# A change to a kernel

A Trainium2 kernel in raw Bass. Each change is traced through the code before it is run; then its result is given, and at the end why.

## The inputs

From the reference program:

~~~python
D_MODEL = 1024
BATCH = 1
SEQ = 128
DEPTH = 2
DEC_BATCH = 1
DEC_SEQ = 256
PAST_LEN = 128
GRID_W = 64
N_EVEN = (DEPTH + 1) // 2
N_ODD = DEPTH // 2
H_A = 4
DK_A = 128
DV_A = D_MODEL // 2 // H_A
F_A = H_A * DK_A
CHUNK = 64
H_B = 8
KV_B = 2
G_B = H_B // KV_B
HD_B = D_MODEL // 2 // H_B
WINDOW = 128
QBLK = 128
H_C = 8
HD_C = D_MODEL // (2 * H_C)
D_FF = 4 * D_MODEL
ROPE_BASE = 10000.0
EPS = 1e-6
D_MIX = D_MODEL
EVEN_SIZES = (F_A, F_A, F_A, H_A * DV_A, H_A * DV_A, H_B * HD_B, KV_B * HD_B, KV_B * HD_B)
EVEN_COLS = 3 * F_A + 2 * H_A * DV_A + (H_B + 2 * KV_B) * HD_B
ODD_W = H_C * 2 * HD_C
ODD_COLS = 3 * ODD_W
kernel_name = "hybrid_dit_hgrn2_swa_diffattn_step"
F32 = jnp.float32
_drawn_inputs = setup_inputs
def setup_inputs(seed: int = 0) -> dict:
    key = jax.random.key(seed)
    ks = jax.random.split(key, 27)
    D = D_MODEL
    def nrm(k, shape, scale=1.0):
        return scale * jax.random.normal(k, shape, F32)
    return {
        'x_prompt': nrm(ks[0], (BATCH, SEQ, D)),
        'x_sample': nrm(ks[1], (DEC_BATCH, DEC_SEQ, D)),
        'cache_k_swa': nrm(ks[2], (DEC_BATCH, N_EVEN, PAST_LEN, KV_B, HD_B)),
        'cache_v_swa': nrm(ks[3], (DEC_BATCH, N_EVEN, PAST_LEN, KV_B, HD_B)),
        'state_hgrn': nrm(ks[4], (DEC_BATCH, N_EVEN, 2, H_A, DK_A, DV_A), 0.5),
        'cache_k_diff': nrm(ks[5], (DEC_BATCH, N_ODD, PAST_LEN, H_C, 2, HD_C)),
        'cache_v_diff': nrm(ks[6], (DEC_BATCH, N_ODD, PAST_LEN, H_C, 2 * HD_C)),
        'c': nrm(ks[7], (DEC_BATCH, D)),
        'c_ctx': nrm(ks[8], (D,)),
        'norm_w': 1.0 + nrm(ks[9], (DEPTH, 2, D), 0.02),
        'w_ada': nrm(ks[10], (DEPTH, D, 6 * D), 0.5 * D ** -0.5),
        'b_ada': nrm(ks[11], (DEPTH, 6 * D), 0.01),
        'w_in_even': nrm(ks[12], (N_EVEN, D, EVEN_COLS), D ** -0.5),
        'w_out_even': nrm(ks[13], (N_EVEN, D_MIX, D), D_MIX ** -0.5),
        'hgrn_lb_logits': nrm(ks[14], (N_EVEN, 2, F_A), 0.5),
        'hgrn_norm_w': 1.0 + nrm(ks[15], (N_EVEN, DV_A), 0.02),
        'swa_qnorm_w': 1.0 + nrm(ks[16], (N_EVEN, HD_B), 0.02),
        'swa_knorm_w': 1.0 + nrm(ks[17], (N_EVEN, HD_B), 0.02),
        'swa_sink': nrm(ks[18], (N_EVEN, H_B), 0.5),
        'w_in_odd': nrm(ks[19], (N_ODD, D, ODD_COLS), D ** -0.5),
        'w_out_odd': nrm(ks[20], (N_ODD, ODD_W, D), ODD_W ** -0.5),
        'diff_qnorm_w': 1.0 + nrm(ks[21], (N_ODD, HD_C), 0.02),
        'diff_knorm_w': 1.0 + nrm(ks[22], (N_ODD, HD_C), 0.02),
        'diff_lambda_p': nrm(ks[23], (N_ODD, 4, HD_C), 0.1),
        'diff_subln_w': 1.0 + nrm(ks[24], (N_ODD, 2 * HD_C), 0.02),
        'w_mlp1': nrm(ks[25], (DEPTH, D, D_FF), D ** -0.5),
        'w_mlp2': nrm(ks[26], (DEPTH, D_FF, D), D_FF ** -0.5),
    }
def setup_inputs(seed=0):
    import zlib
    import numpy as np
    out = dict(_drawn_inputs(seed))
    spreads = {}
    factors = {'cache_k_swa': 5.718,
     'cache_v_swa': 4.376,
     'state_hgrn': 8.0,
     'hgrn_norm_w': 8.0,
     'swa_qnorm_w': 8.0,
     'swa_knorm_w': 2.908,
     'swa_sink': 8.0,
     'diff_qnorm_w': 8.0,
     'diff_knorm_w': 3.52,
     'diff_subln_w': 32.994,
     'cache_k_diff': 8.0,
     'cache_v_diff': 8.0}
    for name, (base, spread) in spreads.items():
        noise = np.random.default_rng([zlib.crc32(name.encode()), seed]).standard_normal(out[name].shape)
        drawn = base * np.exp(spread * noise) if base else spread * noise
        out[name] = jnp.asarray(drawn.astype(out[name].dtype))
    for name, factor in factors.items():
        out[name] = (out[name] * factor).astype(out[name].dtype)
    return out
~~~

## The kernel

This version passes the check below. Parts that the changes do not touch are left out, as marked.

~~~python
import math
from contextlib import ExitStack
import numpy as np
import concourse.bass as bass
from concourse import mybir
F32 = mybir.dt.float32
F32R = mybir.dt.float32r
BF16 = mybir.dt.bfloat16
U8 = mybir.dt.uint8
I32 = mybir.dt.int32
ALU = mybir.AluOpType
ACT = mybir.ActivationFunctionType
# ... lines 13 to 15 left out
KT = D // P
NTOK = 384
# ... lines 18 to 28 left out
U_EVEN, U_OUT_E, U_MLP0, U_ODD, U_OUT_O, U_MLP1 = 0, 13, 17, 49, 61, 65
# ... lines 30 to 36 left out
STREAM += [("u", _u) for _u in range(15, U_ODD + 2)]
for _i in range(12):
    STREAM += [("a", 36 + _i), ("u", U_ODD + 2 + _i)]
STREAM += [("u", _u) for _u in range(U_ODD + 14, N_UNITS)]
# ... lines 41 to 55 left out
def psum_uses():
    sc, tb, ob = [], ["vecs0", "vecs1"], []
    sc.append("norm0")
    for k in range(KT):
        tb += [f"x{k}", f"ada{k}"]
        ob.append(f"ada{k}")
    def swa(s):
        if s >= 2:
            tb.extend([f"swaP{s - 2}.0", f"swaP{s - 2}.1"])
            ob.append(f"swaO{s - 2}")
        if s < N_SWA:
            sc.append(f"swa{s}")
    def even_jobs(jobs):
        for name in jobs:
            kind, i = job(name)
            if kind == "hg":
                sc.append(name)
            elif kind == "tq":
                tb.extend([f"tq{j}" for j in range(4)])
            elif kind == "tk":
                tb.append("tk")
            elif kind == "tile":
                sc.append("att8")
                tb.extend(["kf_turned", "kb_turned"])
                ob.extend(["state_f", "state_b"])
            elif kind == "swa":
                swa(i)
# ... lines 83 to 90 stand in the diff
        if a < 36:
            ob.append(f"ada{a}")
    for n, name in enumerate(EVEN_TAIL):
        even_jobs([name])
        tail_ada(TAIL_ADA + n)
    for h in range(H_A):
        ob.append(f"hgO{h}")
        if h:
            tb.append(f"hgN{h - 1}")
        tail_ada(33 + h)
    tb.append("hgN3")
    sc.append("norm1")
    sc.append("norm2")
    def diff(s):
        if s >= 3 and s % 3 == 2:
            tb.append(f"dN{(s - 3) // 3}")
        if 2 <= s < N_DIFF + 2:
            tb.append(f"dP{s - 2}")
        if s < N_DIFF:
            sc.append(f"d{s}")
        if s >= 2 and (s - 2) % 3 == 2:
# ... lines 112 to 122 stand in the diff
def odd_slots(u, half):
    if u == 12:
        return list(range(18, N_DIFF + 3)) if half == 0 else []
# ... lines 126 to 134 stand in the diff
def step_backbone_kernel(nc, t):
    ctx = ExitStack()
    with ctx:
        def sb(name, shape, dt=F32):
            return ctx.enter_context(nc.sbuf_tensor(name, shape, dt))
        def sem(name):
            return ctx.enter_context(nc.semaphore(name))
        xT = sb("xT", [P, KT, NTOK])
        opH = sb("opH", [P, KT, NTOK], F32R)
        opL = sb("opL", [P, KT, NTOK], F32R)
        raw = sb("raw", [P, RAW, KT, UC])
        wH = sb("wH", [P, 2, KT, UC], F32R)
        wL = sb("wL", [P, 2, KT, UC], F32R)
        nbuf = sb("nbuf", [P, 2, NTOK])
        rstd = sb("rstd", [P, NTOK])
        ident = sb("ident", [P, P])
        ones = sb("ones", [P, P])
        vecs = sb("vecs", [P, P + 26])
        cst = sb("cst", [P, KT, 32])
        mods = sb("mods", [P, 2, 48, 2])
        scale1 = sb("scale1", [P, 4, KT, 2])
        adarow = sb("adarow", [P, UC])
# ... lines 157 to 211 left out
        TB = ctx.enter_context(nc.psum_tensor("TB", [P, 512], F32))
# ... lines 213 to 242 left out
        w_high, w_split, gemm_done = sem("w_high"), sem("w_split"), sem("gemm_done")
        g_free = [sem(f"g_free{i}") for i in range(2)]
        sc_full, sc_free = sem("sc_full"), sem("sc_free")
        tb_full, tb_free = sem("tb_full"), sem("tb_free")
# ... lines 247 to 266 left out
        def _(sp):
            def load(src, pos, wait=None):
                if wait is not None:
                    sp.wait_ge(*wait)
                elif pos >= RAW:
# ... lines 272 to 274 left out
                    elif n < 36:
                        sp.wait_ge(ob_free, OB_USE[f"ada{n}"] + 1)
                    else:
                        sp.wait_ge(tb_free, TB_USE[f"adaM{n}"] + 1)
# ... lines 279 to 298 left out
            for pos, (kind, n) in enumerate(STREAM[:POS["u", U_MLP0]]):
                if kind == "a":
                    load_ada(n)
                elif n < 13:
# ... lines 303 to 322 left out
            for pos in range(POS["u", U_ODD], POS["u", U_MLP1]):
                kind, n = STREAM[pos]
                if kind == "a":
                    load_ada(n)
                elif n < U_OUT_O:
                    load(unit_cols(t["w_in_odd"][0], ODD_COLS[n - U_ODD]), pos)
                else:
                    load(unit_cols(t["w_out_odd"][0], (n - U_OUT_O) * UC), pos)
            sp.wait_ge(tb_free, TB_USE["adaM47"] + 1)
            with sp.Fori(0, 4) as g:
                for i in range(8):
                    load(mlp_unit(1, i, g), POS["u", U_MLP1] + i, (w_split, U_MLP1 + i - 3 + 8 * g))
            for k0, k1 in ((0, 6), (6, 8)):
                sp.wait_ge(tb_free, TB_USE[f"y{k1 - 1}"] + 1)
                cols = slice(P * k0, P * k1)
                sp.dma_start(t["y_prompt"][0][:, cols], yout[:, 0, cols]).then_inc(out_dma, 16)
                sp.dma_start(t["y_sample"][0].rearrange("(a p) d -> p a d", p=P)[:, :, cols],
                             yout[:, 1:3, cols]).then_inc(out_dma, 16)
            sp.wait_ge(out_dma, 16 * 8)
            sp.wait_ge(kd_out, 16 * 4)
        @block.tensor
        def _(pe):
            def take(buf, name):
                uses, free = {"sc": (SC_USE, sc_free), "tb": (TB_USE, tb_free), "ob": (OB_USE, ob_free)}[buf]
                if uses[name]:
# ... lines 348 to 354 stand in the diff
                    pe.wait_ge(w_split, u + 1 + 8 * g)
                    if u >= 2:
                        pe.wait_ge(g_free[s], u // 2 + 4 * g)
                mm = None
                for n in range(4 * half, 4 * half + 4):
                    k = order[n]
                    if ready is not None:
                        ready(n)
                    first, last = n == 0, n == KT - 1
                    passes = ((wH, mH), (wH, mL), (wL, mH))
                    if form == "fm":
                        for m in range(2):
                            for q, (w, a) in enumerate(passes):
                                mm = pe.matmul(G[:, s, 512 * m:512 * m + NTOK], w[:, s, k, P * m:P * m + P],
                                               a[:, k, :], start=first and q == 0, stop=last and q == 2)
                    else:
                        for tt in range(TT):
                            for q, (w, a) in enumerate(passes):
# ... lines 373 to 380 stand in the diff
                pe.wait_ge(raw_in[pos % RAW], 16 * (pos // RAW + 1))
                take(buf, f"{name}{a}")
                for k in range(KT):
                    j = k % 4
                    mm = pe.matmul(out[32 * j:32 * j + 32, 0:UC], cst[:, k, :], raw[:, pos % RAW, k, :],
                                   start=k < 4, stop=k >= 4, skip_group_check=True, tile_position=(0, 32 * j))
                mm.then_inc(done, 1)
            def ada_turn(a):
                if a < 36:
                    pe.wait_ge(ob_free, OB_USE[f"ada{a}"] + 1)
                take("tb", f"ada{a}")
# ... lines 392 to 397 stand in the diff
                pe.wait_ge(sq_set, KT * n + k + 1)
                mm = pe.matmul(SC[:, 0:NTOK], ones[:, :], nbuf[:, k % 2, :], start=k == 0, stop=k == KT - 1)
                mm.then_inc(sc_full if k == KT - 1 else sq_used, 1)
            def last_norm_sums(n):
                norm_sum(n, KT - 2)
                norm_sum(n, KT - 1)
            pe.wait_ge(vec_in, 16 * 7)
            pe.wait_ge(const_in, 16)
            turn(TB[:, 0:P], vrow0[:, :]).then_inc(tb_full, 1)
            take("tb", "vecs1")
            turn(TB[:, 0:26], vrow1[:, :], 26).then_inc(tb_full, 1)
            pe.wait_ge(x_in, 32)
            pe.wait_ge(ones_set, 1)
            for k in range(KT):
                take("tb", f"x{k}")
                for tt in range(TT):
                    mm = turn(TB[:, P * tt:P * tt + P], xin[:, tt, P * k:P * k + P])
                mm.then_inc(tb_full, 1)
                if k == 0:
                    pe.wait_ge(cst_set, 1)
                ada_mm(k)
                if k:
                    norm_sum(0, k - 1)
                ada_turn(k)
            norm_sum(0, KT - 1)
            def op_ready(n_before):
                return lambda n: pe.wait_ge(op_set, n_before + n + 1)
# ... lines 425 to 435 left out
            def swa_turn(b, hh):
# ... lines 437 to 439 left out
                for kt in range((hi - lo) // P):
                    mm = turn(TB[:, P * kt:P * kt + P], swa_probs(b)[:, hh, P * kt:P * kt + P])
                mm.then_inc(tb_full, 1)
            def swa(s):
                if s >= 2:
                    swa_turn(s - 2, 0)
                if s < N_SWA:
# ... lines 447 to 449 left out
                    pe.wait_ge(tb_free, TB_USE["tk"] + 1)
# ... lines 451 to 460 left out
                if s >= 2:
# ... lines 462 to 469 left out
                    for hh in range(2):
                        pe.wait_ge(tb_free, TB_USE[f"swaP{b}.{hh}"] + 1)
# ... lines 472 to 475 left out
            def turn_q():
                pe.wait_ge(rope_set, 2)
                for j in range(4):
                    take("tb", f"tq{j}")
                    for tt in range(TT):
                        mm = turn(TB[:, P * tt:P * tt + P], qout[:, tt, P * j:P * j + P])
                    mm.then_inc(tb_full, 1)
            def turn_k():
# ... lines 484 to 486 left out
                for tt in range(TT):
                    turn(TB[:, P * tt:P * tt + P], kout[:, tt, :])
                turn(TB[:, NTOK:512], swaK[:, :]).then_inc(tb_full, 1)
# ... lines 490 to 492 left out
            def tile():
# ... lines 494 to 501 left out
                for d, name in enumerate(("kf_turned", "kb_turned")):
                    take("tb", name)
                    for h in range(H_A):
                        mm = turn(TB[:, P * h:P * h + P], hseg(Ek, d, h, 0))
                    mm.then_inc(tb_full, 1)
                for d, name in enumerate(("state_f", "state_b")):
                    take("ob", name)
                    pe.wait_ge(tb_free, TB_USE[("kf_turned", "kb_turned")[d]] + 1)
                    for h in range(H_A):
                        mm = pe.matmul(OB[:, P * h:P * h + P], kk[:, 1, 4 * d + h, :], vtok[:, 0, P * h:P * h + P],
                                       start=True, stop=True, skip_group_check=True)
                    mm.then_inc(ob_full, 1)
            def even_jobs(jobs):
                for name in jobs:
                    kind, i = job(name)
                    if kind == "hg":
                        hg(i)
                    elif kind == "swa":
                        swa(i)
                    elif kind == "tq":
                        turn_q()
                    elif kind == "tk":
                        turn_k()
                    elif kind == "tile":
                        tile()
# ... lines 527 to 537 stand in the diff
                if a < 36:
                    ada_mm(a)
            SWA_FIRST = [4, 5, 6, 7, 0, 1, 2, 3]
            def out_half(u, half):
                gemm_half(u, half, "fm", (opH, opL), op_ready(KT) if u == 13 else None, SWA_FIRST)
            for n, name in enumerate(EVEN_TAIL):
                even_jobs([name])
                tail_ada(TAIL_ADA + n)
                if name == "pre":
                    out_half(13, 0)
            pe.wait_ge(sc_free, SC_USE["att8"] + 1)
            pe.wait_ge(s0_set, 1)
            def v_of(tt, h):
                return vtok[:, tt, P * h:P * h + P]
            def hg_norm(h):
                take("tb", f"hgN{h}")
                pe.wait_ge(ob_free, OB_USE[f"hgO{h}"] + 1)
                pe.matmul(TB[:, 0:NTOK], ones[:, :], nbuf[:, h % 2, :], start=True, stop=True).then_inc(tb_full, 1)
            S0s = X[:, 0, 0:8, 0:P]
            for h in range(H_A):
                take("ob", f"hgO{h}")
                sums = [[(v_of(0, h), att[:, 3 * h, :])],
# ... lines 560 to 582 left out
            def mlp_group(base, g, n_op, finish=None):
                for i in range(8):
                    ready = None
                    if i == 0:
                        ready = op_ready(n_op)
                    if i == 4:
                        done = 16 if base == U_MLP1 else 0
                        ready = lambda n: pe.wait_ge(hid_set, done + 4 * g + n // 2 + 1) if n % 2 == 0 else None
                    for half in range(2):
                        gemm_half(base + i, half, "fm", (opH, opL) if i < 4 else (hidH, hidL), ready, g=g)
                        if finish is not None and i > 4:
                            finish(2 * (i - 5) + half)
            with pe.Fori(0, 3) as g:
                mlp_group(U_MLP0, g, 2 * KT)
            mlp_group(U_MLP0, 3, 2 * KT, lambda k: norm_sum(2, k))
            last_norm_sums(2)
            def diff(s):
                if s >= 3 and s % 3 == 2:
                    h = (s - 3) // 3
                    take("tb", f"dN{h}")
                    pe.wait_ge(ob_free, OB_USE[f"dO{h}"] + 1)
                    pe.matmul(TB[:, 0:NTOK], ones[:, :], nbuf[:, h % 2, :], start=True,
                              stop=True).then_inc(tb_full, 1)
                if 2 <= s < N_DIFF + 2:
                    b = s - 2
                    lo, hi = keys_of(b % 3)
                    take("tb", f"dP{b}")
                    pe.wait_ge(dw_set, b + 1)
                    for kt in range((hi - lo) // P):
                        mm = turn(TB[:, P * kt:P * kt + P], DW[:, b % 2, P * kt:P * kt + P])
                    mm.then_inc(tb_full, 1)
                if s < N_DIFF:
# ... lines 615 to 621 stand in the diff
                    mm.then_inc(sc_full, 1)
                if 2 <= s < N_DIFF + 2:
                    b = s - 2
                    h, ti = b // 3, b % 3
                    if ti == 0:
                        take("ob", f"dO{h}")
                        pe.wait_ge(g_free[(U_ODD + 3 * (h // 2) + 2) % 2], (U_ODD + 3 * (h // 2) + 2) // 2 + 1)
                    pe.wait_ge(tb_free, TB_USE[f"dP{b}"] + 1)
                    vals = [dv[:, 0, P * h:P * h + P]] if ti == 0 else \
                        [dv[:, 1, P * h:P * h + P], dv[:, 2, P * h:P * h + P], dvc[:, P * h:P * h + P]]
                    for n, v in enumerate(vals):
                        mm = pe.matmul(OB[:, P * ti:P * ti + P], v, DPT[:, P * n:P * n + P], start=n == 0,
                                       stop=n == len(vals) - 1, skip_group_check=True)
                    if ti == 2:
                        mm.then_inc(ob_full, 1)
            def turns(u, half):
                for name in odd_turns(u, half):
                    take("tb", name)
                    if name.startswith("kc"):
                        pe.wait_ge(odd_in, 16 * 3)
                        for h in range(4):
# ... lines 643 to 664 stand in the diff
                    u = ODD_OUT_SLOTS.index(s)
                    gemm_half(U_OUT_O + u, 0, "fm", (opH, opL), op_ready(4 * KT) if u == 0 else None)
            for u in range(4):
                for half in range(2):
                    if half == 1 or u > 1:
                        gemm_half(U_OUT_O + u, half, "fm", (opH, opL), op_ready(4 * KT) if u == 0 else None)
                    if u and half == 0:
                        norm_sum(3, 2 * u - 2)
                        norm_sum(3, 2 * u - 1)
            last_norm_sums(3)
            with pe.Fori(0, 3) as g:
                mlp_group(U_MLP1, g, 5 * KT)
            def turn_y(k):
                u = N_UNITS - 4 + k // 2
                take("tb", f"y{k}")
                pe.wait_ge(g_free[u % 2], u // 2 + 1)
                for tt in range(TT):
                    mm = turn(TB[:, P * tt:P * tt + P], xT[:, k, P * tt:P * tt + P])
                mm.then_inc(tb_full, 1)
            mlp_group(U_MLP1, 3, 5 * KT, turn_y)
            turn_y(KT - 2)
            turn_y(KT - 1)
        @block.scalar
        def _(act):
# ... lines 689 to 693 left out
            def full(buf, name):
                uses, filled = {"sc": (SC_USE, sc_full), "tb": (TB_USE, tb_full), "ob": (OB_USE, ob_full)}[buf]
                act.wait_ge(filled, uses[name] + 1)
            def unit_out(u, n_cols):
                act.wait_ge(gemm_done, u + 1)
                g = G[:, u % 2, :]
                return g.rearrange("p (m n) -> p m n", m=2)[:, :, 0:NTOK] if n_cols == "fm" else g[:, 0:3 * UC]
            def split_high(u, pos, g=0):
                act.wait_ge(raw_in[pos % RAW], 16 * (pos // RAW + 1) + 16 * (8 // RAW) * g)
                if u >= 2:
                    act.wait_ge(gemm_done, u - 1 + 8 * g)
# ... lines 705 to 708 left out
            def ada_copy(a):
                if a < 36:
                    full("ob", f"ada{a}")
                    act.activation(adarow[:, :], OB[:, 0:UC], ACT.Copy).then_inc(ob_free, 1)
                else:
                    full("tb", f"adaM{a}")
                    act.activation(adarow[:, :], TB[:, 0:UC], ACT.Copy).then_inc(tb_free, 1)
# ... lines 716 to 728 left out
            def shift(n):
                part = SH1 if n % 2 == 0 else SH2
                for k in range(KT):
                    act.wait_ge(scaled_set, KT * n + k + 1)
                    for c, (a, b) in enumerate(((0, P), (P, NTOK))):
                        ins = act.activation(opH[:, k, a:b], nbuf[:, k % 2, a:b], ACT.Identity,
# ... lines 735 to 738 left out
            act.activation(vecs[:, 0:P], TB[:, 0:P], ACT.Copy).then_inc(tb_free, 1)
            full("tb", "vecs1")
            act.activation(vecs[:, P:P + 26], TB[:, 0:26], ACT.Copy).then_inc(tb_free, 1)
            act.wait_ge(tb_free, 2)
# ... lines 743 to 746 left out
            for k in range(KT):
                full("tb", f"x{k}")
                act.activation(xT[:, k, :], TB[:, 0:NTOK], ACT.Copy).then_inc(tb_free, 1)
                act.wait_ge(tb_free, TB_USE[f"x{k}"] + 1)
# ... lines 751 to 753 left out
                ada_copy(k)
# ... lines 755 to 771 left out
            def silu_part(dst, u):
                settle(act.activation(dst.rearrange("p (m n) -> p m n", m=2), unit_out(u, "fm"), ACT.Exp, scale=-1.0))
                settle(act.activation(dst, dst, ACT.Ln, bias=ones[:, 0:1]))
                act.activation(dst, dst, ACT.Exp, scale=-1.0).then_inc(silu_sig, 1)
# ... lines 776 to 784 left out
            def swa(s):
                if s >= 2:
                    b = s - 2
                    nk = P if b // 4 == 0 else NTOK
                    for hh in range(2):
                        full("tb", f"swaP{b}.{hh}")
                        act.activation(PT[:, NTOK * hh:NTOK * hh + nk], TB[:, 0:nk], ACT.Copy).then_inc(tb_free, 1)
# ... lines 792 to 815 left out
            def tile():
                full("sc", "att8")
                act.activation(kk[:, 0, 0:8, :].rearrange("p a b -> p (a b)"), SC[:, :], ACT.Copy).then_inc(sc_free, 1)
                for d, name in enumerate(("kf_turned", "kb_turned")):
                    full("tb", name)
                    act.activation(kk[:, 1, 4 * d:4 * d + 4, :].rearrange("p a b -> p (a b)"), TB[:, :],
                                   ACT.Copy).then_inc(tb_free, 1)
# ... lines 823 to 829 left out
            def even_jobs(jobs):
                for n, name in enumerate(jobs):
# ... lines 832 to 834 left out
                    elif kind == "swa":
# ... lines 836 to 838 left out
                    elif kind == "tq":
                        for j in range(4):
                            full("tb", f"tq{j}")
                            act.activation(qT[:, j, :], TB[:, 0:NTOK], ACT.Copy).then_inc(tb_free, 1)
                    elif kind == "tk":
                        full("tb", "tk")
                        act.activation(kT[:, :], TB[:, :], ACT.Copy).then_inc(tb_free, 1)
                        act.dma_start(t["new_k_swa"][0, 0].rearrange("s n d -> s (n d)"), kout[:, 0, :]).then_inc(out_dma, 16)
                        act.dma_start(t["new_v_swa"][0, 0].rearrange("s n d -> s (n d)"), vout[:, 0, :]).then_inc(out_dma, 16)
                    elif kind == "pre":
                        tile_exps()
                    elif kind == "tile":
                        tile()
            def head_read(name, dst, sq):
                full("ob", name)
                act.activation(dst, OB[:, 0:NTOK], ACT.Copy)
                act.activation(sq, OB[:, 0:NTOK], ACT.Square).then_inc(ob_free, 1)
            def head_rstd(name, n):
# ... lines 857 to 859 left out
                act.activation(rstd[:, :], TB[:, 0:NTOK], ACT.Ln, bias=epsc[:, :], scale=1.0 / P).then_inc(tb_free, 1)
                act.wait_ge(tb_free, TB_USE[name] + 1)
                act.activation(rstd[:, :], rstd[:, :], ACT.Exp, scale=-0.5).then_inc(ro_rstd, 1)
            for u in range(13):
                ada_copy(8 + u)
# ... lines 865 to 869 left out
                elif u in Q_A:
                    silu_part(hq[:, 6 * (u - 4):6 * (u - 4) + 6, :].rearrange("p a b -> p (a b)"), u)
                elif u in GATE:
# ... lines 873 to 875 left out
                elif u in V_A:
                    i = u - V_A[0]
                    act.activation(vtok[:, :, UC * i:UC * i + UC], unit_out(u, "tok").rearrange("p (a b) -> p a b", a=TT),
                                   ACT.Copy).then_inc(g_free[u % 2], 1)
                elif u in Q_SWA:
                    act.activation(swa_sq(u), unit_out(u, "tok"), ACT.Square)
                    act.activation(swa_raw(u), unit_out(u, "tok"), ACT.Copy).then_inc(g_free[u % 2], 1)
                else:
                    act.wait_ge(rope_set, 1)
                    g3 = unit_out(u, "tok").rearrange("p (a b) -> p a b", a=TT)
# ... lines 886 to 894 left out
            for n, name in enumerate(EVEN_TAIL):
                even_jobs([name])
                ada_copy(TAIL_ADA + n)
                if name == "swa13":
                    act.wait_ge(ob_free, OB_USE[f"swaO{N_SWA - 1}"] + 1)
                    for k in range(4):
                        act.activation(opH[:, 4 + k, :], obuf[:, k, :], ACT.Copy).then_inc(oph_set, 1)
            for h in range(H_A + 1):
# ... lines 903 to 906 left out
                if h < 3:
                    ada_copy(33 + h)
            for h in range(H_A):
                act.wait_ge(ro_set, h + 1)
                act.activation(opH[:, h, :], hq[:, 3 * h:3 * h + 3, :].rearrange("p a b -> p (a b)"),
                               ACT.Copy).then_inc(oph_set, 1)
            for u in range(13, 17):
                act.wait_ge(gemm_done, u + 1)
# ... lines 915 to 919 left out
            def mlp_group(base, g, pos, n_hid, last, turned_out=None, finish=None):
                for i in range(8):
# ... lines 922 to 926 left out
                    if i < 4:
                        act.wait_ge(gemm_done, u + 1 + 8 * g)
# ... lines 929 to 937 left out
                    if i <= 5 or (i == 6 and not last):
# ... lines 939 to 951 left out
            split(U_ODD + 1)
            act.wait_ge(lamr_set, 1)
            act.activation(lam2, lam2, ACT.Exp).then_inc(lam_exp, 1)
            def diff(s):
# ... lines 956 to 958 left out
                if 2 <= s < N_DIFF + 2:
                    b = s - 2
                    nk = P if b % 3 == 0 else NTOK
                    full("tb", f"dP{b}")
                    act.activation(DPT[:, 0:nk], TB[:, 0:nk], ACT.Copy).then_inc(tb_free, 1)
                if s >= 2 and (s - 2) % 3 == 2:
                    h = (s - 2) // 3
                    head_read(f"dO{h}", doT[:, h, :], nbuf[:, h % 2, :])
                if s < N_DIFF:
                    nk = P if s % 3 == 0 else NTOK
                    act.wait_ge(dnegm_set, s + 1)
                    if s >= 2:
                        act.wait_ge(dw_set, s - 1)
                    for c in range(2):
                        ins = act.activation(DP[:, s % 2, c, 0:nk], SC[:, 512 * c:512 * c + nk], ACT.Exp,
                                             bias=negm[:, c:c + 1], scale=HD ** -0.5,
                                             accum_out=dssum[:, s % 2, c:c + 1])
                    ins.then_inc(sc_free, 1)
            def turned(u, half):
                for name in odd_turns(u, half):
                    full("tb", name)
                    if name.startswith("kc"):
                        n = int(name[2])
                        act.activation(dkT[:, 4 * n:4 * n + 4, NTOK:512], TB[:, :].rearrange("p (a b) -> p a b", a=4),
# ... lines 983 to 995 stand in the diff
                    if j:
                        act.wait_ge(rope_set, 3 + 2 * j + part - 1)
                    act.activation(dsq[:, part, :], g, ACT.Square)
                    act.activation(draw[:, part, :], g, ACT.Copy).then_inc(g_free[(U_ODD + u) % 2], 1)
# ... lines 1000 to 1012 stand in the diff
                act.wait_ge(ro_set, H_A + h + 1)
                act.activation(opH[:, h, :], doT[:, h, :], ACT.Copy).then_inc(oph_set, 1)
            for s in odd_slots(12, 0):
                if s in (19, 20):
                    head_high(2 * (s - 19))
                    head_high(2 * (s - 19) + 1)
                diff(s)
            for h in range(4, H_C):
                head_high(h)
            for u in range(4):
                act.wait_ge(gemm_done, U_OUT_O + u + 1)
                if u < 3:
                    split(U_OUT_O + u + 2)
                squares(3, U_OUT_O + u, 2 * u)
            norm_rstd(3)
            shift(3)
            act.wait_ge(out_dma, 16 * 4)
            act.wait_ge(kd_out, 16 * 4)
            with act.Fori(0, 3) as g:
                mlp_group(U_MLP1, g, b1, 16, False)
            def copy_y(k):
                full("tb", f"y{k}")
                act.activation(yout[:, :, P * k:P * k + P], TB[:, 0:NTOK].rearrange("p (a b) -> p a b", a=TT),
                               ACT.Copy).then_inc(tb_free, 1)
# ... lines 1037 to 1040 left out
        def _(dve):
# ... lines 1042 to 1046 left out
            def full(buf, name):
                uses, filled = {"sc": (SC_USE, sc_full), "tb": (TB_USE, tb_full)}[buf]
# ... lines 1049 to 1054 left out
            def ada(a):
                layer, j = a // ADA_COLS, 2 * (a % ADA_COLS)
                full("tb", f"ada{a}")
                if a:
                    dve.wait_ge(mods_set, a)
                src = TB[:, 0:UC].rearrange("p (i g c) -> p i c g", i=2, g=4)[:, :, 0:2, :]
                dve.tensor_reduce(adat, src, AX.X, ALU.add).then_inc(tb_free, 1)
                dve.wait_ge(tb_free, TB_USE[f"ada{a}"] + 1)
                b = bada[:, layer, j:j + 2].rearrange("p (i o) -> p i o", o=1).broadcast_to([P, 2, 2])
                dve.tensor_tensor(mods[:, layer, j:j + 2, :], adat, b, ALU.add).then_inc(mods_set, 1)
# ... lines 1065 to 1070 left out
            def modulate(n, n_op):
# ... lines 1072 to 1074 left out
                for k in range(KT + 1):
# ... lines 1076 to 1082 left out
                    if k:
# ... lines 1084 to 1086 left out
                        for c, (a, b) in enumerate(spans):
                            ins = dve.scalar_tensor_tensor(opL[:, q, a:b], nbuf[:, q % 2, a:b],
                                                           mods[:, n // 2, KT * part + q, c:c + 1],
                                                           opH[:, q, a:b].bitcast(F32), ALU.add, ALU.subtract)
                        ins.then_inc(op_set, 1)
            def residual(u, gate, layer, tile0, g=0):
                dve.wait_ge(gemm_done, u + 1 + 8 * g)
# ... lines 1094 to 1113 left out
            for a in range(8):
                if a == 6:
                    split_low(0)
                ada(a)
# ... lines 1118 to 1135 left out
            def silu_mul(dst, u, n, scale):
                dve.wait_ge(silu_sig, n)
                g = G[:, u % 2, :].rearrange("p (m n) -> p m n", m=2)[:, :, 0:NTOK]
                d = dst.rearrange("p (m n) -> p m n", m=2)
# ... lines 1140 to 1175 left out
            def swa(s):
                if 1 <= s < N_SWA + 1:
# ... lines 1178 to 1180 left out
                    if b >= 2:
                        dve.wait_ge(tb_full, TB_USE[f"swaP{b - 2}.1"] + 1)
# ... lines 1183 to 1209 left out
            def even_jobs(jobs, then=lambda: None):
                steps_done = []
                for name in jobs:
                    kind, i = job(name)
                    if kind == "hg":
                        hg_pick(i)
                        steps_done.append(i)
                    elif kind == "swa":
                        swa(i)
                    elif kind == "pre":
                        tile()
                then()
                for i in steps_done:
                    hg_muls(i + 1)
            def low_part(k, src, n_oph):
                dve.wait_ge(oph_set, n_oph)
                dve.tensor_tensor(opL[:, k, :], src, opH[:, k, :].bitcast(F32), ALU.subtract).then_inc(op_set, 1)
            for u in range(13):
                even_jobs(EVEN_SIDE.get((u, 0), []))
                if u in (1, 2, 3, 4):
                    scans(u - 1)
                def unit_work():
                    if u in Z_F + Z_B:
                        forget(u)
                    elif u in Q_A:
                        silu_mul(hq[:, 6 * (u - 4):6 * (u - 4) + 6, :].rearrange("p a b -> p (a b)"), u, u - 3,
                                 P ** -0.5)
                    elif u in GATE:
                        i = u - GATE[0]
                        silu_mul(qout[:, :, :].rearrange("p a b -> p (a b)")[:, 768 * i:768 * i + 768], u, 3 + i, 1.0)
# ... lines 1240 to 1246 stand in the diff
                    count = 12 if u in Q_SWA else 6
                    qk_scale(swa_raw(u)[:, 0:HD * count], u - 5, count)
                if u == 5:
                    hg_muls(0)
            for n, name in enumerate(EVEN_TAIL):
                even_jobs([name])
                if n:
                    ada(TAIL_ADA + n - 1)
                if name == "swa13":
                    for k in range(4):
                        low_part(4 + k, obuf[:, k, :], KT + k + 1)
            def head_scale(n, x, w, gate):
                dve.wait_ge(ro_rstd, n + 1)
                if gate is None:
                    dve.scalar_tensor_tensor(x, x, w, rstd[:, :], ALU.mult, ALU.mult).then_inc(ro_set, 1)
                else:
                    settle(dve.scalar_tensor_tensor(x, x, w, rstd[:, :], ALU.mult, ALU.mult))
                    dve.tensor_tensor(x, x, gate, ALU.mult).then_inc(ro_set, 1)
            gate_all = qout[:, :, :].rearrange("p a b -> p (a b)")
            dve.wait_ge(g_free[1], 6)
            dve.wait_ge(g_free[0], 7)
            for h in range(H_A):
                ada(32 + h)
# ... lines 1270 to 1280 left out
            def mlp_group(layer, base, g, pos, n_hid, last):
                for i in range(8):
# ... lines 1283 to 1293 left out
                    if i <= 5 or (i == 6 and not last):
# ... lines 1295 to 1302 left out
            split_low(U_ODD + 1)
# ... lines 1304 to 1309 left out
            def diff(s):
                if 1 <= s < N_DIFF + 1:
                    b = s - 1
                    nk = P if b % 3 == 0 else NTOK
                    dve.wait_ge(sc_free, SC_USE[f"d{b}"] + 1)
                    if b >= 2:
                        dve.wait_ge(tb_full, TB_USE[f"dP{b - 2}"] + 1)
                    dp, dw, r = DP[:, b % 2, :, 0:nk], DW[:, b % 2, 0:nk], drden[:, b % 2, :]
                    settle(dve.reciprocal(r, dssum[:, b % 2, :]))
                    settle(dve.tensor_tensor(r[:, 1:2], r[:, 1:2], lam, ALU.mult))
                    settle(dve.tensor_scalar(dw, dp[:, 1, :], r[:, 1:2], None, ALU.mult))
                    dve.scalar_tensor_tensor(dw, dp[:, 0, :], r[:, 0:1], dw, ALU.mult,
                                             ALU.add).then_inc(dw_set, 1)
                if s < N_DIFF:
                    nk = P if s % 3 == 0 else NTOK
                    full("sc", f"d{s}")
                    settle(dve.tensor_reduce(mx, SC[:, :].rearrange("p (a b) -> p a b", a=2)[:, :, 0:nk], AX.X, ALU.max))
                    if s:
                        dve.wait_ge(sc_free, SC_USE[f"d{s - 1}"] + 1)
                    dve.tensor_scalar(negm, mx, -HD ** -0.5, None, ALU.mult).then_inc(dnegm_set, 1)
                if s >= 3 and s % 3 == 2:
                    h = (s - 3) // 3
                    head_scale(H_A + h, doT[:, h, :], subs, None)
            for u in range(12):
# ... lines 1334 to 1346 stand in the diff
            for s in odd_slots(12, 0):
                if s in (19, 20):
                    for h in (2 * (s - 19), 2 * (s - 19) + 1):
                        low_part(h, doT[:, h, :], 4 * KT + h + 1)
                diff(s)
            for h in range(4, H_C):
                low_part(h, doT[:, h, :], 4 * KT + h + 1)
            for u in range(4):
                residual(U_OUT_O + u, G1, 1, 2 * u)
                if u < 3:
                    split_low(U_OUT_O + u + 2)
            scales(3, 48)
            modulate(3, 5 * KT)
            with dve.Fori(0, 3) as g:
                mlp_group(1, U_MLP1, g, b1, 16, False)
            mlp_group(1, U_MLP1 + 24, 0, b1 + 24, 28, True)
        @block.gpsimd
        def _(pool):
            steps = [0]
            def settle(ins):
                steps[0] += 1
                ins.then_inc(pool_step, 1)
# ... lines 1369 to 1373 left out
            def tables(dst, w0):
                for n in range(2):
                    for cs in range(2):
                        w = wrow[:, w0 + n:w0 + n + 1, :].broadcast_to([P, 2, HD])
                        ins = pool.tensor_tensor(dst[:, n, cs, :, :], trig[:, cs, :, :], w, ALU.mult)
                return ins
            settle(tables(ropeE, 0))
            pool.wait_ge(tb_full, TB_USE[f"x{KT - 1}"] + 1)
# ... lines 1382 to 1460 left out
            for name in EVEN_TAIL:
# ... lines 1462 to 1464 left out
                elif kind == "pre":
# ... lines 1466 to 1485 left out
            for j in range(4):
                for part in range(2):
                    pool.wait_ge(xr_set, 3 + 2 * j + part + 1)
                    if j:
                        pool.wait_ge(tb_full, TB_USE[f"t{3 * (j - 1) + part}.1"] + 1)
# ... lines 1491 to 1527 left out
    half = HD // 2
# ... lines 1529 to 1553 left out
~~~

## The check

Each version is built for the chip and then run in the instruction-level simulator with its race detector on. The run must end, and the outputs must be finite and agree with the reference within bounds. A version can fail by a data race, a semaphore race, a deadlock, NaN or inf, wrong values, a read of memory that it has not written, or a refusal by the build. The simulator fills memory that was never written with NaN and refuses most reads of bytes that still belong to an earlier tile. The race detector takes semaphore waits and drains, with what follows from them, as order. Queue order serves between TensorE's matmuls and transposes, except in the row-tile case below; on another engine it does not order a compute instruction's write after an earlier compute instruction's read, whatever the distance. It also counts as data races, when nothing orders them, two engines on one PSUM bank and 32-partition quadrant, reads included; two matmuls from different row tiles of one tiling mode into one bank and quadrant; and two Pool instructions in which different Q7 cores both read or both write the same 16 partitions, the cores being counted from each operand's start partition. A wait on an engine's compute instruction covers its earlier compute instructions. Most reads of SBUF or PSUM bytes last written under another tensor's name are refused, padding included.

## Change 1, to the kernel above

~~~diff
--- before.py
+++ after.py
@@ -83,8 +83,8 @@
     for u in range(13):
         ob.append(f"ada{8 + u}")
         even_jobs(EVEN_SIDE.get((u, 0), []))
+        tb.append(f"ada{8 + u}")
         even_jobs(EVEN_SIDE.get((u, 1), []))
-        tb.append(f"ada{8 + u}")
     def tail_ada(a):
         if a > TAIL_ADA:
             tb.append(f"ada{a - 1}")
@@ -112,11 +112,14 @@
             ob.append(f"dO{(s - 2) // 3}")
     for u in range(13):
         for half in range(2):
-            tb.extend(odd_turns(u, half))
+            if u < 12:
+                tb.extend(odd_turns(u, half))
+            elif half == 0:
+                tb.extend(odd_turns(u, 0) + odd_turns(u, 1))
+            if u < 12:
+                tb.append(f"ada{36 + u}" if half else f"adaM{36 + u}")
             for s in odd_slots(u, half):
                 diff(s)
-            if u < 12:
-                tb.append(f"ada{36 + u}" if half else f"adaM{36 + u}")
     sc.append("norm3")
     tb.extend([f"y{k}" for k in range(KT)])
     return [{name: n for n, name in enumerate(uses)} for uses in (sc, tb, ob)]
@@ -126,9 +129,9 @@
     j = u // 3
     return [] if j == 0 else [6 * (j - 1) + 2 * (u % 3) + half]
 def odd_turns(u, half):
-    if half:
-        return ["kc0", "kc1"] if u == 1 else []
-    return [f"t{u - 2}.0", f"t{u - 2}.1"] if u >= 2 and (u - 2) % 3 < 2 else []
+    if u == 1:
+        return [f"kc{half}"]
+    return [f"t{u - 2}.{half}"] if u >= 2 and (u - 2) % 3 < 2 else []
 SC_USE, TB_USE, OB_USE = psum_uses()
 def followed_by_swa(jobs, n):
     return n + 1 < len(jobs) and jobs[n + 1].startswith("swa")
@@ -348,7 +351,7 @@
                     pe.wait_ge(free, uses[name])
             def turn(out, src, n=P):
                 return pe.transpose(out, src, ident[0:n, 0:n])
-            def gemm_half(u, half, form, moving, ready=None, order=range(KT), g=0):
+            def gemm_half(u, half, form, moving, ready=None, order=range(KT), g=0, between=()):
                 mH, mL = moving
                 s = u % 2
                 if half == 0:
@@ -373,8 +376,10 @@
                                 mm = pe.matmul(G[:, s, UC * tt:UC * tt + UC], a[:, k, P * tt:P * tt + P],
                                                w[:, s, k, :], start=first and q == 0 and tt != 1,
                                                stop=last and q == 2, skip_group_check=True)
-                if half == 1:
-                    mm.then_inc(gemm_done, 1)
+                    if last:
+                        mm.then_inc(gemm_done, 1)
+                    if between and n % 4 in (0, 2):
+                        between[n % 4 // 2]()
             def ada_mm(a):
                 pos = POS["a", a]
                 buf, out, done, name = ("ob", OB, ob_full, "ada") if a < 36 else ("tb", TB, tb_full, "adaM")
@@ -392,6 +397,8 @@
                 for i in range(2):
                     mm = turn(TB[:, P * i:P * i + P], adarow[:, P * i:P * i + P])
                 mm.then_inc(tb_full, 1)
+            def nothing():
+                pass
             def norm_sum(n, k):
                 if k == 0:
                     take("sc", f"norm{n}")
@@ -527,11 +534,9 @@
             for u in range(13):
                 form = "tok" if u in Q_SWA + KV_SWA + V_A else "fm"
                 for half in range(2):
-                    gemm_half(u, half, form, (opH, opL), op_ready(0) if u == 0 else None)
-                    if half == 0:
-                        ada_mm(8 + u)
+                    gemm_half(u, half, form, (opH, opL), op_ready(0) if u == 0 else None,
+                              between=(nothing, lambda: (ada_turn if half else ada_mm)(8 + u)))
                     even_jobs(EVEN_SIDE.get((u, half), []))
-                ada_turn(8 + u)
             def tail_ada(a):
                 if a > TAIL_ADA:
                     ada_turn(a - 1)
@@ -615,7 +620,7 @@
                     h, ti = s // 3, s % 3
                     lo, hi = keys_of(ti)
                     take("sc", f"d{s}")
-                    pe.wait_ge(tb_free, TB_USE[f"t{3 * (h // 2) + 1}.1"] + 1)
+                    pe.wait_ge(tb_free, TB_USE[f"t{3 * (h // 2) + 1}.{h % 2}"] + 1)
                     for c in range(2):
                         mm = pe.matmul(SC[:, 512 * c:512 * c + hi - lo], dqT[64 * c:64 * c + 64, h, P * ti:P * ti + P],
                                        dkT[64 * c:64 * c + 64, h, lo:hi], start=True, stop=True)
@@ -643,22 +648,19 @@
                             c = D // 2 * int(name[2]) + P * h
                             mm = turn(TB[:, P * h:P * h + P], dkc[:, c:c + P])
                     else:
-                        n = int(name[-1])
+                        n = half
                         pe.wait_ge(rope_set, 3 + 2 * ((u - 2) // 3) + (u - 2) % 3 + 1)
                         for tt in range(TT):
                             mm = turn(TB[:, P * tt:P * tt + P], dout[:, (u - 2) % 3, tt, P * n:P * n + P])
                     mm.then_inc(tb_full, 1)
             for u in range(12):
                 for half in range(2):
-                    gemm_half(U_ODD + u, half, "tok", (opH, opL), op_ready(3 * KT) if u == 0 else None)
-                    turns(u, half)
+                    gemm_half(U_ODD + u, half, "tok", (opH, opL), op_ready(3 * KT) if u == 0 else None,
+                              between=(lambda: turns(u, half), lambda: (ada_turn if half else ada_mm)(36 + u)))
                     for s in odd_slots(u, half):
                         diff(s)
-                    if half == 0:
-                        ada_mm(36 + u)
-                    else:
-                        ada_turn(36 + u)
             turns(12, 0)
+            turns(12, 1)
             for s in odd_slots(12, 0):
                 diff(s)
                 if s in ODD_OUT_SLOTS:
@@ -983,13 +985,14 @@
                                        ACT.Copy).then_inc(tb_free, 1)
                     else:
                         dst = (dqT, dkT)[(u - 2) % 3]
-                        act.activation(dst[:, 2 * ((u - 2) // 3) + int(name[-1]), 0:NTOK], TB[:, 0:NTOK],
+                        act.activation(dst[:, 2 * ((u - 2) // 3) + half, 0:NTOK], TB[:, 0:NTOK],
                                        ACT.Copy).then_inc(tb_free, 1)
             for u in range(12):
                 turned(u, 0)
+                ada_copy(36 + u)
                 for s in odd_slots(u, 0):
                     diff(s)
-                ada_copy(36 + u)
+                turned(u, 1)
                 g = unit_out(U_ODD + u, "tok")
                 part, j = u % 3, u // 3
                 if part < 2:
@@ -1000,13 +1003,13 @@
                 else:
                     act.activation(dv[:, :, UC * j:UC * j + UC], g.rearrange("p (a b) -> p a b", a=TT),
                                    ACT.Copy).then_inc(g_free[(U_ODD + u) % 2], 1)
-                turned(u, 1)
                 for s in odd_slots(u, 1):
                     diff(s)
                 split(U_ODD + u + 2)
                 if part < 2:
                     qk_rs(3 + 2 * j + part + 1, 12)
             turned(12, 0)
+            turned(12, 1)
             act.wait_ge(g_free[(U_ODD + 11) % 2], (U_ODD + 11) // 2 + 1)
             act.dma_start(t["new_v_diff"][0, 0].rearrange("s h e -> s (h e)"), dv[:, 0, :]).then_inc(out_dma, 16)
             def head_high(h):
@@ -1240,7 +1243,7 @@
                     elif u in Q_SWA + KV_SWA:
                         count = 12 if u in Q_SWA else 6
                         qk_norm(swa_sq(u)[:, 0:HD * count], u, count)
-                    ada(8 + u)
+                ada(8 + u)
                 even_jobs(EVEN_SIDE.get((u, 1), []), unit_work)
                 split_low(u + 2)
                 if u in Q_SWA + KV_SWA:
@@ -1334,13 +1337,13 @@
                 part, j = u % 3, u // 3
                 for s in odd_slots(u, 0):
                     diff(s)
+                ada(36 + u)
                 if part < 2:
                     qk_norm(dsq[:, part, :], U_ODD + u, 12)
                 else:
                     dve.wait_ge(g_free[(U_ODD + u) % 2], (U_ODD + u) // 2 + 1)
                 for s in odd_slots(u, 1):
                     diff(s)
-                ada(36 + u)
                 split_low(U_ODD + u + 2)
                 if part < 2:
                     qk_scale(draw[:, part, :], 3 + 2 * j + part + 1, 12)
~~~

### Trace

1. The diff, hunk by hunk.
- `psum_uses`, even: `ada{8 + u}` on TB moves ahead of the jobs of `(u, 1)`.
- `psum_uses`, odd: TB order becomes turns, ada, diff slots; both `t10` turns are listed at u = 12, half 0.
- `odd_turns`: one name per half (`kc{half}`, `t{u-2}.{half}`).
- `gemm_half`: new `between`; `gemm_done` is incremented inside the loop at `last`.
- `nothing` is added.
- PE even loop: `ada_mm`, `ada_turn` run inside the halves.
- PE `diff`: the wait names `.{h % 2}`.
- PE odd loop: turns and ada run inside the halves; `turns(12, 1)` is added.
- ACT odd: `ada_copy` goes before the half-0 diffs, `turned(u, 1)` before `unit_out`, and `turned(12, 1)` is added.
- DVE: `ada(8 + u)` and `ada(36 + u)` move ahead of the unit's own work.

2. `gemm_half`. Half 0 runs n = 0..3, half 1 runs n = 4..7. `between[n % 4 // 2]` gives entry 0 at n = 0 and 4, and entry 1 at n = 2 and 6. `last` is n = 7, where `mm` is still the last G matmul: the helpers have their own `mm`. `gemm_done` therefore rises once per unit, as before, inside `Fori` too. Calls without `between` see an empty tuple. The lambdas run in the same iteration, so their captured `u` and `half` are current.

3. Does other TensorE work in the middle of an open G group clear its bits? The Trainium skill (PSUM page) confines `first_mm` to the output's bank and quadrants. The inserted outputs are TB and OB, separate tensors from G. `ada_mm` uses column tiles `(0, 32 * j)`, all of row tile 0, so no pair of row tiles meets. Closed.

4. TB numbering, odd.
- u = 0: adaM36, ada36.
- u = 1: kc0, adaM37, kc1, ada37.
- u = 3: t1.0, adaM39, diff(0), t1.1, ada39, diff(1).
- u = 11, half 1: no turn (9 % 3 is 0), then ada47 and the diff slot.
- u = 12: t10.0, t10.1, then diffs 18 onward.

PE runs `turns`, then ada, then `diff` in each half, and `turns(12, 0)`, `turns(12, 1)` before the tail. These agree with the list. Every name still looked up exists: `t{3 * (j - 1) + part}.1` on Pool has u - 2 in 0, 1, 3, 4, 6, 7.

5. ACT, odd iteration: turned(u, 0), ada_copy, diffs of half 0, turned(u, 1), `unit_out`. Could PE stop inside half 1 for ACT while ACT waits on `gemm_done`? PE at n = 4 takes `t.1`, needing the earlier TB uses freed: t.0, adaM and dP of half 0, all before `unit_out`. At n = 6 `ada_turn` needs `t.1` freed, and `turned(u, 1)` precedes `unit_out` too. Its hunk move is what closes this.

6. DVE, odd: `diff` of half 0, then `ada(36 + u)`, then `qk_norm`. PE's half-1 diff takes TB after `ada{36+u}`, which DVE frees before waiting on unit u. The turn is issued at n = 6, before `gemm_done` at n = 7. No cycle. `rope_set` for unit u - 2 comes from work ending iteration u - 2, where `split(U_ODD + u)` needs only unit u - 2 done.

7. The narrowed wait. diff(0) at u = 3, half 0: h = 0, waits for t1.0, which fills `dkT` index 0; t1.1 comes in half 1. diff(3) at u = 4, half 1: h = 1, waits for t1.1. diff(6) at u = 6, half 0: h = 2, waits for t4.0. diff(18): t10.0, issued ahead. The full old wait at diff(0) would have named a turn not yet issued, so the change is needed. `dqT` turns and kc0, kc1 have smaller TB numbers and are covered.

8. kc0 is now copied to `dkT` before `gemm_done` of unit 1. PE has passed unit 0 with `op_ready(3 * KT)`, so modulation is finished; `odd_in` is still awaited before `dkc` is read. Data and destination columns are unchanged.

9. `dout` reuse: Pool waits on `tb_full` for the `.1` turn of the earlier column group. That is now at half 1 of u = 3(j-1) + part + 2, one unit before unit 3j + part itself, so it is met. PE increments cover earlier PE reads.

10. `adarow`: `ada_copy(a + 1)` waits for the next `ada_mm`, issued on PE after `ada_turn(a)`; the completion covers the earlier read. Closed.

11. Raw loads, odd: `ada_mm` moves from after half 0 to n = 2. PE signals nothing between n = 2 and 3, so no new load dependence arises there. The same holds for `ada_mm(8 + u)` in the even loop.

12. Even loop. `ada_turn(8 + u)` at n = 6 needs `ob_free` from `ada_copy(8 + u)`, the first line of ACT's iteration, and the TB uses of `(u, 0)` freed. Where ACT does the jobs of `(u, 0)` is in the lines left out after `ada_copy`; the printed TB order (u,0), ada, (u,1) is consistent with PE. No printed line puts those jobs behind `unit_out`.

13. Removed fences on DVE. `ada` holds `wait_ge(tb_free, ...)` on its own increment, which covers all earlier DVE work, and `full("tb", ...)`, which covers PE. In the odd loop, does `diff` need it? `mx` is rewritten after `sc_free` of d{s-1}, which ACT raises after `dnegm_set`. DW and `drden` are reused after `tb_full` of dP{b-2}, which PE issues after `dw_set`. Both close without `ada`.

14. The same in the even loop: `forget(u)` to `scans(u)` in the next iteration, and `silu_mul` at u = 5 to `hg_muls(0)`, lose `ada` between them. The bodies of `forget`, `scans` and `hg_muls` are left out, so their own waits cannot be read. Printed neighbours carry explicit waits: `wait_ge(g_free[1], 6)` and `wait_ge(g_free[0], 7)` before `gate_all`, and `tb_full` on swaP{b-2}.1 before probabilities are rewritten. No race follows from a printed line.

15. `mods`: ada 8..20 and 36..47 keep their order, so `wait_ge(mods_set, a)` holds and `adat` is not overwritten early.

16. Forecast: it passes. The riskiest new access is PE's diff(0) read of `dkT` before t1.1 exists, closed by the `.{h % 2}` wait on t1.0. The remaining doubt is a hidden DVE dependence in the even loop that leaned on the moved `ada`, which would show as a data race.

Verdict before the run: it passes the check (chance of passing: 75 in 100).

### Result

The version passed the check.

## Why change 1 passed

A near version deadlocked:

~~~text
DeadlockException: Deadlock detected!
simulate(): machine quiescent with 7 timeline(s) still parked — deadlock:
  Core 0: PE waits for ACT, ACT waits for PE.
  The program has branches, so an instruction said to be still to come may never run.
  Core 0: PE is stuck at I-4697 (EventSemaphore, just before kernel.py:350): tb_free (Sem119) is 143 and must be >= 154. ACT I-6991 (Activation, kernel.py:985) would add 1, but ACT is stuck at it; 19 more instructions would add to it.
[cut]
~~~

From that version to this one:

~~~diff
--- before.py
+++ after.py
@@ -113,5 +113,8 @@
     for u in range(13):
         for half in range(2):
-            tb.extend(odd_turns(u, half))
+            if u < 12:
+                tb.extend(odd_turns(u, half))
+            elif half == 0:
+                tb.extend(odd_turns(u, 0) + odd_turns(u, 1))
             if u < 12:
                 tb.append(f"ada{36 + u}" if half else f"adaM{36 + u}")
~~~

The near version broke at the end of the odd layer. `take` makes PE wait until `tb_free` reaches the name's position in the list, so the list must follow PE's issue order. That rule comes from the code.

PE now issues `turns(12, 0)` and `turns(12, 1)` together, before the loop over `odd_slots(12, 0)`, and ACT copies them in that order. `tb.extend(odd_turns(u, 0) + odd_turns(u, 1))` at u = 12, half 0, lists both turns ahead of slots 18 to 26.

The near version listed `odd_turns(u, half)`, so t10.1 came after those slots. With N_DIFF = 24 (eight heads by three tiles; its line is left out), they use TB for dP16 to dP23 and dN5 to dN7: 8 + 3 = 11. The message has `tb_free` at 143 against 154, a gap of 11. The "19 more instructions" fit those 11 plus the eight `y{k}` uses.

PE thus waited for frees of TB uses, transposes and norm sums, that it would issue only later. ACT likely waited in `turned(12, 1)` for t10.1 to be full; the message does not name the turn. In this version t10.1 directly follows t10.0, so its wait is met at 143. The simulator pass settles nothing about the chip.

The trace in hindsight. The forecast was right. Step 4 decided it, by setting "t10.0, t10.1, then diffs 18 onward" beside PE's calls; the last step ranked the narrowed `dkT` wait higher, though the near run broke at the TB order.

Step 4 is false at "u = 11, half 1: no turn (9 % 3 is 0)": `(u - 2) % 3 < 2` holds for 0, so the half has t9.1, then ada47, then diff(17). List and PE both take t9.1 there, so the agreement stands.

Step 11 leaves out that the odd loop's `ada_mm` also moved ahead of the half-0 diff slots, which do signal; the pass reports no deadlock from it.

Steps 12 and 14 rested on left-out even-loop lines; the pass shows no deadlock and no race reported there in this run.

To carry over. When PSUM uses are numbered from a list and PE's issue order changes, compare list and calls at the tail iteration too, where a per-half loop in the list may meet straight-line calls in the engine code.
